# Transformer layer: attention, gated side branch and gated feed-forward by Strassen products

A Trainium2 kernel in Tile, and a series of changes to it. Each change is traced through the code, then its result is given.

The kernel cuts fp32 operands into an F32R high part and a low remainder with `split` (a ScalarE copy, then a VectorE subtract), and multiplies them on TensorE in Strassen-style products, mostly of 512-column blocks. Work tiles come from pools by tag, for example `raw` with 3 slots, `hi` with 4 and `lo` with 3. The pair loop over `PAIRS` accumulates the S2, S3 and A22 products in `b1s[i]` and the S1 and S4 products in `b3s[i]`, and `e_norm(i)` then normalises two row tiles. The feed-forward part leaves gated activations in slots of `um`, and `y_sums` forms seven operands per pair and stores them in `a_dram` for the down projection. Tracked dependencies between the accesses to each tile order the engines and the DMAs.

## The inputs

The reference program's inputs, by name, type and shape:

~~~text
x: float32 [1, 1024, 1024]
norm_mix_pre: float32 [1, 1024]
norm_mix_post: float32 [1, 1024]
w_in: float32 [1, 1024, 5128]
b_f: float32 [1, 8]
conv_w: float32 [1, 3, 512]
w_branch: float32 [1, 2, 512, 1024]
w_out: float32 [1, 1024, 1024]
norm_ffn_pre: float32 [1, 1024]
norm_ffn_post: float32 [1, 1024]
w_gate_up: float32 [1, 1024, 5632]
w_down: float32 [1, 2816, 1024]
~~~

## The kernel

This version passes the check below. Parts that the changes do not touch are left out, as marked.

~~~python
from collections import defaultdict, deque
from contextlib import ExitStack
from types import SimpleNamespace
import concourse.bass as bass
import concourse.tile as tile
from concourse import mybir
from concourse.masks import make_identity, make_upper_triangular
from concourse._compat import with_exitstack
F32 = mybir.dt.float32
F32R = mybir.dt.float32r
AF = mybir.ActivationFunctionType
ALU = mybir.AluOpType
PSUM = bass.MemoryType.PSUM
DRAM = bass.MemoryType.DRAM
P = 128
S = 1024
D = 1024
KT = D // P
ST = S // P
NC = 512
H = 8
HD = 64
AW = 512
FH = 2816
NF = FH // P
NK = NF // 2
NG = (NK + 1) // 2
EPS = 1e-6
BIG = 1e30
C_Q, C_K, C_V = 0, 512, 1024
C_GB, C_GC, C_HC = 1544, 2056, 2568
C_GATE_C, C_GATE_A = 3080, 4104
VF = AW + H
HV = VF // 2
TAIL = 4
NPRE = 11
# ... lines 37 to 55 left out
):
# ... lines 57 to 60 left out
        def __init__(self, name):
            self.name, self.engine = name, getattr(bass_nc, name)
# ... lines 63 to 79 left out
    def pool(name, bufs=1, side="left", space=None):
# ... lines 81 to 89 left out
        return stack.enter_context(tc.tile_pool(**kw)), stack.close
    def f32(ap):
        return ap.bitcast(F32)
    def add(o, a, b):
        nc.vector.tensor_tensor(o, a, b, op=ALU.add)
    def sub(o, a, b):
        nc.vector.tensor_tensor(o, a, b, op=ALU.subtract)
    def mul(o, a, b):
        nc.vector.tensor_tensor(o, a, b, op=ALU.mult)
    def pinned(call, *names):
        was, strict[0] = strict[0], names
        call()
        strict[0] = was
    def ahead(call, by=80):
        with tc.high_priority(offset=by):
            call()
    def copy(o, a):
        nc.scalar.activation(o, a, AF.Copy)
    def split(hi, lo, src):
        copy(hi, src)
        sub(lo, src, f32(hi))
# ... lines 111 to 118 left out
    stat.tile([P, 56], F32, name="pad", bufs=1)
    dpool, _ = pool("dram", space=DRAM)
    c_dram = dpool.tile([H, S], F32, name="c_dram")
    v_dram = dpool.tile([S, AW], F32, name="v_dram")
    x2_dram = dpool.tile([S, D], F32, name="x2_dram")
    qk_dram = [dpool.tile([2, P, S], F32, name=f"qk_dram{j}") for j in range(4)]
    ya_dram = [dpool.tile([P, S], F32, name=f"ya_dram{m}") for m in range(4)]
    a_dram = {
        o: [dpool.tile([2, P, NC], F32, name=f"a_dram{o}{g}") for g in range(NG)]
        for o in ("A11", "A12", "A22", "S1", "S2", "S3", "S4")
    }
    pre_dram = [dpool.tile([2, P, NC], F32, name=f"pre_dram{f}") for f in range(NPRE)]
    ri_dram = [dpool.tile([2, S], F32, name=f"ri_dram{j}") for j in range(4)]
    wo_dram = dpool.tile([7, 4, P, 2, NC], F32, name="wo_dram")
    wb_dram = dpool.tile([7, 2, P, 2, NC], F32, name="wb_dram")
    sg_dram = [dpool.tile([2, P, S], F32, name=f"sg_dram{d}") for d in range(8)]
    cw = cpool.tile([P, 4, 4], F32, name="cw")[:, :3, :]
    bf = cpool.tile([P, 2 * H], F32, name="bf")[:, :H]
    ff = cpool.tile([P, ST, H], F32, name="ff")
    ident = cpool.tile([P, P], F32, name="ident")
    make_identity(bass_nc, ident)
    tri = cpool.tile([P, P], F32, name="tri")
    make_upper_triangular(bass_nc, tri)
    ones = cpool.tile([P, P], F32, name="ones")
    nc.vector.memset(ones, 1.0)
    mask = cpool.tile([P, P], F32, name="mask")
    def bcast_row(row, p, by=None, **kw):
        g = p.tile([P, row.shape[-1]], F32, **kw)
        (by or nc.sync).dma_start(g, row.partition_broadcast(P))
        return g
    def st_tile(name, w=1):
        return stat.tile([P, w], F32, tag=name, name=name)
    def rms_scale(ssq, rest=None, tile_=st_tile, w=1):
        return rms_finish(*rms_root(ssq, rest, tile_, w), tile_, w)
# ... lines 153 to 173 left out
    def z_tile(name, dt=F32, w=S):
        return zp.tile([P, S], dt, tag="z", name=name, bufs=2)[:, :w]
    h_pool, h_close = pool("h1", side="right")
    def h_pair(name, shape):
        return [h_pool.tile(shape, F32R, name=f"{name}{t}") for t in "hl"]
# ... lines 179 to 185 left out
    ap.tile([P, 32], F32, name="pad")
# ... lines 187 to 189 left out
    def load_x(st):
        xt = ax.tile([P, D], F32, tag="x", name="xt", bufs=3)
# ... lines 192 to 194 left out
    def vf_tile(tag="vf", dt=F32):
        return ap.tile([P, VF + 8], dt, tag=tag, name=tag, bufs=6)[:, :VF]
    def wv_tile():
        k = len(wrs)
        wrs.append(
            ax.tile([P, VF], F32, tag="wr", name="wr", bufs=4) if k < 4 else vf_tile()
        )
    def load_wv(k):
        nc.sync.dma_start(wrs[k], win[k * P : (k + 1) * P, C_V : C_V + VF])
    strict[0] = engines
    ap.tile([P, D], F32, tag="hn", name="room", bufs=2)
# ... lines 206 to 208 left out
    gm = ax.tile([P, D], F32, name="gm")
# ... lines 210 to 222 left out
    wvh, wvl = (
        av.tile([P, KT, 2, HV + 12], F32R, name=n)[:, :, :, :HV] for n in ("wvh", "wvl")
    )
    spin = psa.tile([P, 4, P], F32, tag="mm", name="spin")
    for _ in range(33):
        nc.tensor.transpose(spin[:, 0, :], ident, ident)
    def split_wv(k, halves="hl"):
        wr = wrs[k].rearrange("p (n c) -> p n c", n=2)
        if "h" in halves:
# ... lines 232 to 234 left out
    def norm_sum(st):
        xt = xq.popleft()
        hn = ap.tile([P, D], F32, tag="hn", name="hn", bufs=2)
# ... lines 238 to 248 left out
    def norm(st):
        xt, hn, ssq = norm_sum(st)
        return norm_rest(st, xt, hn, rms_scale(ssq))
    hraw = ah.tile([P, KT, NC], F32, name="hraw")
    def turned(hn, q):
        tp = psa.tile([P, 4, P], F32, tag="mm", name="tp")
# ... lines 255 to 261 left out
        def rest():
            for q in range(2):
                copy(hraw[:, 4 * q : 4 * q + 4, ss], tps[q])
# ... lines 265 to 292 left out
    def w0_tiles():
        return [
            w0.tile([P, KT, P], dt, tag=n, name=n, bufs=1)
            for n, dt in (("r0", F32), ("h0", F32R), ("l0", F32R))
        ]
    PASSES = dict(hh=(0, wvh), lh=(1, wvh), hl=(0, wvl))
    def v_bank():
        return psa.tile([P, 2, NC], F32, tag="pv", name="pv", bufs=2)
# ... lines 301 to 307 left out
    def v_out(st, pv):
        vs = av.tile([P, VF + 8], F32, tag="vs", name="vs", bufs=2)[:, :VF]
# ... lines 310 to 327 left out
    def high(op, tp):
        copy(op[0], tp)
    def low(op, tp):
        sub(op[1], tp, f32(op[0]))
    def norm_halves():
        xt = xq.popleft()
        hn = ap.tile([P, D], F32, tag="hn", name="hn", bufs=2)
# ... lines 335 to 363 left out
    def v0(k, which, **kw):
        v_mm(pv0, op0, k, which, **kw)
# ... lines 366 to 395 left out
    def v1(k, which, **kw):
        v_mm(pv1, op1, k, which, **kw)
# ... lines 398 to 422 left out
    for st in range(2, ST):
# ... lines 424 to 441 left out
        if st + 1 == ST:
            strict[0] = ("vector", "scalar")
        v_tile(st, ops, rest if st + 1 == ST else None)
        if 4 <= st < ST - 1:
            rest()
        if st > 2:
            strict[0] = ()
    ah_close()
    av_close()
# ... lines 451 to 453 left out
    def flat(t):
        return t.rearrange("p a b -> p (a b)")
    def kblk(t):
        return t.rearrange("p (a b) -> p a b", b=P)
    def wtile(tag, bufs, dt=F32, shape=(P, KT, P)):
        return wpool.tile(list(shape), dt, tag=tag, name=tag, bufs=bufs)
    def raw_t():
        return wtile("raw", 3)
    def hi_t():
        return wtile("hi", 4, F32R)
    def lo_t():
        return wtile("lo", 3, F32R)
    def s4_t():
        return wtile("s4", 1, F32, (P, 4, P))
    def s4h_t():
        return wtile("s4h", 2, F32R, (P, 4, P))
    def s4l_t():
        return wtile("s4l", 2, F32R, (P, 4, P))
    def kmaj(src):
        return src.rearrange("(k p) m -> p k m", p=P)
    LO, UP = slice(0, 4), slice(4, 8)
    def prep_first(src1, there=None):
        if there is None:
            r1 = raw_t()
            nc.sync.dma_start(r1, kmaj(src1))
            h1, l1 = hi_t(), lo_t()
            split(h1, l1, r1)
        else:
            r1, h1, l1 = there
        return dict(A11=(h1[:, LO], l1[:, LO]), A12=(h1[:, UP], l1[:, UP])), r1
    def prep_rest(src2, r1, behind=False, keep=None):
        r2 = raw_t()
        nc.sync.dma_start(r2, kmaj(src2))
        a11, a12, a21, a22 = r1[:, LO], r1[:, UP], r2[:, LO], r2[:, UP]
        sx = wtile("sx", 1)
        s2, s3 = sx[:, LO], sx[:, UP]
        (pinned if behind else lambda call, _: call())(lambda: sub(s3, a11, a21), "vector")
        s1 = a21
        add(s1, a21, a22)
# ... lines 493 to 497 left out
        ops = dict(
            S2=(hx[:, LO], lx[:, LO]), S3=(hx[:, UP], lx[:, UP]),
            S1=(h2[:, LO], l2[:, LO]), A22=(h2[:, UP], l2[:, UP]),
        )
        s4 = a12 if keep == "there" else s4_t()
        sub(s4, a12, s2)
        if keep:
            return {**ops, "S4": s4, "raw": r1}
        h4, l4 = s4h_t(), s4l_t()
        split(h4, l4, s4)
        return {**ops, "S4": (h4, l4)}
    def prep_pair(src1, src2):
        w, r1 = prep_first(src1)
        return {**w, **prep_rest(src2, r1)}
    def prep_rest_alone(src1, src2):
        r1 = raw_t()
        nc.sync.dma_start(r1, kmaj(src1))
        return prep_rest(src2, r1, True)
    def bank(psp, name):
        return psp.tile([P, NC], F32, tag="mm", name=name)
    def prod(ps, w, b, first):
        (ah, al), (bh, bl) = w, b
        kw = {} if first else dict(skip_group_check=True)
        for k in range(4):
            mm3(
                ps,
                (ah[:, k, :], al[:, k, :]),
                (bh[:, k, :], bl[:, k, :]),
                first and k == 0,
                k == 3,
                **kw,
            )
    def t_(tmp, name):
        return tmp.tile([P, NC], F32, tag=name, name=name)
# ... lines 532 to 540 left out
    def strassen(w, hb, psp, tmp, p1=None, mid=None):
        b1 = None
        if p1 is None:
            b1 = bank(psp, "b1")
            prod(b1, w["A11"], hb[B11], True)
            p1 = t_(tmp, "c21")
            copy(p1, b1)
        b2, b3 = bank(psp, "b2"), bank(psp, "b3")
        prod(b2, w["S2"], hb[T2], True)
        c12 = t_(tmp, "c12")
        add(c12, p1, b2)
        prod(b3, w["S1"], hb[T1], True)
        c22 = t_(tmp, "c22")
        add(c22, p1, b3)
        if b1 is not None:
            prod(b1, w["A12"], hb[B21], False)
        prod(b2, w["S3"], hb[T3], False)
        add(c22, c22, b2)
        if mid is not None:
            mid()
        prod(b3, w["S4"], hb[B22], False)
        add(c12, c12, b3)
        prod(b2, w["A22"], hb[T4], False)
        c21 = p1
        add(c21, p1, b2)
        return b1, c12, c21, c22
    class Pairs:
        def __init__(self, srcs, prep=None):
            self.srcs = deque(srcs)
            self.q = deque()
            self.prep = prep or prep_pair
        def more(self):
            if self.srcs and len(self.q) < 2:
                self.q.append(self.prep(*self.srcs.popleft()))
        def get(self, more=True):
            while more and len(self.q) < 2 and self.srcs:
                self.more()
            return self.q.popleft()
# ... lines 579 to 582 left out
    def wcols(c0):
        return win[:, c0 : c0 + P]
# ... lines 585 to 594 left out
        def ft(name):
            return tmp[names.index(name)]
# ... lines 597 to 618 left out
    def forget_store(logf, pre):
# ... lines 620 to 622 left out
        cs_ = t0_.tile([P, H, ST], F32, name="cs_")
        copy(cs_, cps.rearrange("p s h -> p h s"))
        return cs_
    def forget_turn(cs_):
        ctp = bank(psm, "ctp")[:, :P]
        nc.tensor.transpose(ctp[: H * ST, :], cs_.rearrange("p h s -> p (h s)"), ident)
        cT = t0_.tile([H * ST, P], F32, tag="cT", name="cT")
        copy(cT, ctp[: H * ST, :])
        nc.gpsimd.dma_start(c_dram.rearrange("h (s p) -> (h s) p", p=P), cT)
    def cb_of(j, e, again=False):
        key = j, e, again
        if key not in cbs:
            p = t1 if j % 2 and not again else t0_
            by = nc.sync if j else nc.gpsimd
            cbs[key] = bcast_row(c_dram[2 * j + e], p, by, tag="cb", name="cb", bufs=2)
        return cbs[key]
    cbs, qks, stacks, vs_, rsums = {}, {}, {}, {}, {}
    def k_load(j):
        kl = flat(lo_t()) if j % 2 else z_tile("kl", F32R)
        nc.sync.dma_start(f32(kl), qk_dram[j][1])
        qks[j] = [None, kl]
    def q_load(j):
        qks[j][0] = flat(raw_t()) if j else z_tile("q0")
        nc.sync.dma_start(qks[j][0], qk_dram[j][0])
    def qk_tiles(j):
        stacks[j] = flat(hi_t()), flat(lo_t()), flat(hi_t()), qks[j][1]
# ... lines 649 to 659 left out
    def load_v(j):
        if j:
            t = t1.tile([P, ST, P], F32, tag="v", name="v", bufs=2)
# ... lines 663 to 668 left out
    def qk(j, i):
# ... lines 670 to 672 left out
        sps = [pss.tile([P, 2, NC], F32, tag="S", name="sp", bufs=2) for _ in range(1 + wide)]
# ... lines 674 to 690 left out
    def row_of(j, i, e):
        return cb_of(j, e, j == 3 and i > 3)
# ... lines 693 to 697 left out
    def p_tile(t, e):
        if (t, e) not in ps_:
            if t == 1:
                ps_[t, e] = flat(wtile("sx", 1) if e else raw_t())
            else:
                ps_[t, e] = (t1 if t % 2 else t0_).tile([P, S], F32, tag="p", name="pt", bufs=2)
        return ps_[t, e]
    def p_cols(t, i, e):
        o = sum(x + 1 for x in steps[t][1] if x > i) * P
        return p_tile(t, e)[:, o : o + (i + 1) * P]
# ... lines 708 to 732 left out
    def turn_bank(t, e, half, engine, at_=None):
# ... lines 734 to 737 left out
        if (t, e) not in ptTs:
            ptTs[t, e] = (
                t1.tile([P, ST, P], F32, tag="pT", name="ptT", bufs=6)
# ... lines 741 to 743 left out
        if at_ is None:
            tps = pss.tile([P, 4, P], F32, tag="T", name="tps", bufs=2)
# ... lines 746 to 760 left out
    NU = len(steps)
    sps, nms, ps_, ptTs = {}, {}, {}, {}
    def step_qk(t):
        j, rows_ = steps[t]
        if j not in rsums:
            rsums[j] = t0_.tile([P, 4 * ST], F32, tag="rsum", name="rsum", bufs=2)[:, : 2 * ST]
        for i in rows_:
            sps[t, i] = qk(j, i)
    def last_pair(w):
        ma, mb = (pst.tile([P, NC], F32, tag=t, name=t) for t in ("ma", "mb"))
        def pr(ps, a, b, first):
            prod(ps, w[a], h1b[b], first)
# ... lines 773 to 837 left out
    def wb_load(n):
        kk, c = divmod(n, 4)
        if c == 0:
            wrows[:] = [t0_.tile([P, S], F32, tag="p", name="br", bufs=2) for _ in range(2)]
            for row, t in zip((kk, 2 + kk), wrows):
                pinned(
                    lambda: nc.sync.dma_start(t, w_branch[0, 1][row * P : (row + 1) * P, :]),
                    "sync",
                )
# ... lines 847 to 849 left out
        h, l = (t0_.tile([P, S], F32R, tag="cb", name=x, bufs=2) for x in ("bh", "bl"))
# ... lines 851 to 871 left out
    side = defaultdict(list)
    def do(f, *args):
        return lambda: f(*args)
    WB_AT = (2, 3, 4, 5, 7, 8, 10, 11)
    zts = {}
    h1b = [hB11, hB21, hB22]
    for hh, hl in (hT12, hT34):
        h1b += [(hh[:, b], hl[:, b]) for b in range(2)]
    for ij, (kind, j, _, _) in enumerate(jobs):
        work = side.pop(ij, [])
        def mid():
            for cut, _ in work:
                pinned(cut, "vector", "scalar")
        if ij == 2:
            logf_pre = forget_sums()
        if ij == 4:
            cs_ = forget_store(*logf_pre)
        if ij == 5:
            forget_turn(cs_)
        if ij < 2:
            if ij == 0:
                r1 = raw_t()
                nc.sync.dma_start(r1, kmaj(wcols(jobs[1][2])))
                t0_.tile([P, S], F32, tag="p", name="room", bufs=2)
                h1, l1 = (
                    kblk(t0_.tile([P, S], F32R, tag="cb", name=n, bufs=2)) for n in ("h1", "l1")
                )
                split(h1, l1, r1)
                heads = [prep_first(None, t) for t in ((r0, h0, l0), (r1, h1, l1))]
                for _ in range(2):
                    bank(psm, "spare")
                strict[0] = ("tensor", "scalar")
                firsts = strassen_firsts([w for w, _ in heads], h1b, psm, pp)
                strict[0] = ()
            (w, r1), (c11, p1) = heads[ij], firsts[ij]
            w = {**w, **prep_rest(wcols(jobs[ij][3]), r1)}
            if ij == 1:
                pairs.q.append(pairs.prep(*pairs.srcs.popleft()))
            _, c12, c21, c22 = strassen(w, h1b, psm, pp, p1, mid)
        elif ij < len(jobs) - 1:
            if ij == 12:
                k_load(0)
                q_load(0)
            w = pairs.get()
            if ij in (12, 13):
                cb_of(0, ij - 12)
            c11, c12, c21, c22 = strassen(w, h1b, psm, pp, None, mid)
        else:
            w = pairs.get()
            psm_close()
            strict[0] = engines
            pss, pss_close = pool("pss", space=PSUM)
            c11, c12, c21, c22 = last_pair(w)
        if kind == "qk":
            so = pp.tile([P, NC], F32, tag="so", name="so")
# ... lines 927 to 929 left out
        elif kind == "z":
            zt = z_tile("zt")
            mul(zt[:, n1], c21, c11)
            mul(zt[:, n2], c12, c22)
            zts[j] = zt
        elif kind == "gb":
            for m, parts in ((j, (c11, c12)), (j + 1, (c21, c22))):
                zt = zts.pop(m)
                for n in range(2):
                    o = n * NC
                    ot = pp.tile([P, NC], F32, tag="so", name="ot")
# ... lines 941 to 943 left out
                    for t in (1, 0):
# ... lines 945 to 950 left out
                        )
                    yt = ot if parts[n] is c11 else parts[n]
                    mul(yt, ot, parts[n])
                    nc.gpsimd.dma_start(ya_dram[m][:, o : o + NC], yt)
        else:
            so = c11
            strict[0] = ()
            if ij < len(jobs) - 1:
                so = pp.tile([P, NC], F32, tag="so", name="so")
# ... lines 960 to 974 left out
    um = um_pool.tile([P, KT, S], F32, name="um")
    yb_pool, yb_close = pool("yb", side="right")
    yb = yb_pool.tile([P, 4, S], F32, tag="yb", name="yb", bufs=1)
    tp_, tp_close = pool("att3")
    def halves_of(n):
        return [
            tp_.tile([P, 4, NC], F32R, tag=f"y{t}{n}", name=f"y{t}{n}", bufs=1) for t in "hl"
        ]
    ya2 = [halves_of(n) for n in range(2)]
    def sg_tile():
        return tp_.tile([P, NC], F32, tag="sg", name="sg", bufs=4)
# ... lines 986 to 995 left out
    def halve(hi, lo, src):
        copy(hi, src)
        return lambda: sub(lo, src, f32(hi))
    def split_ya(n, m):
        yh, yl = ya2[n]
        return halve(yh[:, m, :], yl[:, m, :], yas.pop((n, m)))
# ... lines 1002 to 1015 left out
    def branch_a(d, n, psp, tag):
        ns = (n1, n2)[n]
        ps = psp.tile([P, NC], F32, tag=tag, name="pba")
# ... lines 1019 to 1025 left out
    FILL = [(d, n) for n in range(2) for d in range(2)]
    FILL += [(d, n) for d in range(2, 6) for n in range(2)] + [(6, 0)]
    def filler():
        for d, n in FILL:
            yield from branch_a(d, n, pst, "mb")
    invs, rbs = {}, {}
    def inverse(j):
        invs[j] = st_tile("ri", 2 * ST)
        nc.vector.reciprocal(invs[j], rsums[j])
    def inverse_rows(j, psp, tag, bufs=1):
        tr = psp.tile([P, 4, P], F32, tag=tag, name="tr", bufs=bufs)[: 2 * ST, 0, :]
        nc.tensor.transpose(tr, invs[j], ident)
        def drain():
            rT = t0_.tile([H * ST, P], F32, tag="cT", name="rT")[: 2 * ST]
# ... lines 1040 to 1044 left out
            rb = rbs[j] = tp_.tile([P, S], F32, tag="rb", name="rb", bufs=1)
# ... lines 1046 to 1051 left out
    def pv_pair(t):
        j, rows_ = steps[t]
        k0 = 0
        for i in rows_:
            if i % 4 == 3:
                po[0] = pst.tile([P, 4, P], F32, tag="ma", name="po")
# ... lines 1058 to 1072 left out
    def divide(j, n):
        ns = (n1, n2)[n]
        mul(yb[:, j, ns], yb[:, j, ns], rbs[j][:, ns])
# ... lines 1076 to 1084 left out
    def khalf(t):
        return t.rearrange("p (k a) b -> p k (a b)", k=2)
# ... lines 1087 to 1098 left out
    def cut_b11():
        tb[B11] = tuple(khalf(wtile("raw", 3, F32R)) for _ in range(2))
        return halve(*tb[B11], yb11)
    def form_t1():
        sub(yb11, yb12, yb11)
    def cut_t1():
        tb[T1] = khalf(wtile("raw", 3, F32R)), khalf(wtile("sx", 1, F32R))
        return halve(*tb[T1], yb11)
# ... lines 1107 to 1144 left out
    for t in range(2, NU + 2):
# ... lines 1146 to 1162 left out
        if t == NU:
            lasts = []
            for e, engines in enumerate((("ACT", "DVE"), ("DVE", "ACT"))):
                two = pss.tile([P, 2, NC], F32, tag="S", name="tps2", bufs=2)
# ... lines 1167 to 1213 left out
        for f in lows + muls + at.pop(t, []):
            f()
    assert not at and not cuts and next(fill, None) is None, (at, cuts)
    pss_close()
    pst_close()
    psm, psm_close = pool("psm2", 8, space=PSUM)
    t1_close()
    wx, wx_close = pool("wx", side="right")
    def x_tile(n, p=None):
        if n == 3:
            p, tag = yb_pool, "yb"
        else:
            p, tag = p or wx, f"x{n}"
        return p.tile([P, 2, 4, NC], F32R, tag=tag, name=f"x{n}", bufs=1)
    def both(t):
        return t[:, 0], t[:, 1]
    wo = [None] * 7
    def load_wo(o, k):
        nc.sync.dma_start(f32(wo[o][:, :, k, :]), wo_dram[o, k])
    PAIRS = ST // 2
    firsts, s3 = [None] * PAIRS, [None] * PAIRS
    def blocks(i):
        a, b = (slice(t * P, (t + 1) * P) for t in (2 * i, 2 * i + 1))
        return um[:, LO, a], um[:, UP, a], um[:, LO, b], um[:, UP, b]
    def first_ops(i, th, tl):
        a = slice(2 * i * P, (2 * i + 1) * P)
        if i % 2:
            split(th, tl, um[:, :, a])
            firsts[i] = dict(A11=(th[:, LO], tl[:, LO]), A12=(th[:, UP], tl[:, UP]))
        else:
            firsts[i] = {}
            if i:
                th, tl = ((t[:, LO], t[:, UP]) for t in (th, tl))
            for o, src, h, l in zip(("A11", "A12"), blocks(i), th, tl):
                split(h, l, src)
                firsts[i][o] = h, l
    def kept_halves(t):
        return t[:, n1], t[:, n2]
    def minus(i, o, a, b, op=ALU.subtract):
        e = nc.vector if i else nc.gpsimd
        e.tensor_tensor(o, a, b, op=op)
    def sums(i, t):
# ... lines 1256 to 1260 left out
        minus(i, a12, a12, a11)
    wo[B11], wo[B21] = x_tile(0), x_tile(1)
    temps = wx.tile([P, 8, NC], F32, tag="x2", name="temps", bufs=1)
    p_s = [
        x for _ in range(2) for x in kept_halves(t0_.tile([P, S], F32, tag="cb", name="p_s", bufs=2))
    ]
    v_s, u_s = ([temps[:, 4 * i + u, :] for u in range(4)] for i in range(2))
    def gate(d, ns, sg=None):
        sg = sg_tile() if sg is None else sg
        nc.sync.dma_start(sg, sg_dram[d][1, :, ns])
        return sg
    def prod_b(ps, o, u, b, first):
        (wh, wl), (bh, bl) = wb[o], tb[b]
        kw = {} if first else dict(skip_group_check=True)
        for k in range(2):
# ... lines 1276 to 1279 left out
            )
    def merge(d, ns, t, c, sg):
        if d == KT - 1:
            nc.scalar.activation(sg, sg, AF.Sigmoid)
# ... lines 1284 to 1302 left out
    pbanks = [psm.tile([P, NC], F32, tag="mm", name="pbp") for _ in range(4)]
# ... lines 1304 to 1319 left out
    tb[B21] = tuple(
        t0_.tile([P, S], F32R, tag="p", name="b21", bufs=2).rearrange("p (k c) -> p k c", k=2)
# ... lines 1322 to 1326 left out
    vbanks = [psm.tile([P, NC], F32, tag="mm", name="pbv") for _ in range(4)]
# ... lines 1328 to 1388 left out
    def st2(name, bufs=2):
        return ep.tile([P, 2], F32, tag=name, name=name, bufs=bufs)
    def scale2(ssq):
        return rms_scale(ssq, None, lambda n, w: st2(n), 2)
    def square(src, acc):
        junk = ep.tile([P, NC], F32, tag="junk", name="junk")
        nc.scalar.activation(junk, src, AF.Square, accum_out=acc)
# ... lines 1396 to 1399 left out
    for i in range(1, PAIRS):
        sums(i, ep.tile([P, 4, P], F32, name="s3") if i == 3 else sx[:, 4 * i - 4 : 4 * i])
    strict[0] = ()
    def load_xt(st):
        xt = ep.tile([P, D], F32, name="xt") if st % 3 == 2 else z_tile("xt")
        nc.gpsimd.dma_start(xt, x2d[st * P : (st + 1) * P, :])
        return xt
# ... lines 1407 to 1411 left out
    def first(i):
        b1s[i] = pk.tile([P, NC], F32, tag="p1", name="p1")
        prod(b1s[i], firsts[i]["A11"], wob[B11], True)
        t = raw_t() if i < 3 else ep.tile([P, KT, P], F32, name="keep")
# ... lines 1416 to 1422 left out
    def rest_ops(i):
        a = slice(2 * i * P, (2 * i + 1) * P)
        b = slice((2 * i + 1) * P, (2 * i + 2) * P)
        hx, lx = hi_t(), lo_t()
        split(hx[:, LO], lx[:, LO], um[:, LO, a])
        h1, l1 = hi_t(), lo_t()
        split(h1, l1, um[:, :, b])
        split(hx[:, UP], lx[:, UP], s3[i])
        h4, l4 = s4h_t(), s4l_t()
        split(h4, l4, um[:, UP, a])
        return dict(
            S2=(hx[:, LO], lx[:, LO]), S3=(hx[:, UP], lx[:, UP]),
            S1=(h1[:, LO], l1[:, LO]), A22=(h1[:, UP], l1[:, UP]),
            S4=(h4, l4),
        )
    def p_s2(i):
        prod(b1s[i], rests[i]["S2"], wob[T2], False)
        copy(keeps[i][:, n2], b1s[i])
    def p_s1(i):
        b3s[i] = bank(psm, "b3")
        prod(b3s[i], rests[i]["S1"], wob[T1], True)
    def p_s3(i):
        prod(b1s[i], rests[i]["S3"], wob[T3], False)
        c22s[i] = t_(fe, "c22")
        def keep():
            copy(c22s[i], b1s[i])
            add(c22s[i], c22s[i], b3s[i])
        ahead(keep)
        square(c22s[i], qbs[i][:, 1:2])
    def p_s4(i):
        prod(b3s[i], rests[i]["S4"], wob[B22], False)
        add(keeps[i][:, n2], keeps[i][:, n2], b3s[i])
        square(keeps[i][:, n2], qbs[i][:, 0:1])
    def p_a22(i):
        prod(b1s[i], rests[i]["A22"], wob[T4], False)
        square(b1s[i], qas[i][:, 1:2])
    def e_norm(i):
        qa = qas[i]
        add(qa, qa, qbs[i])
        rs = scale2(qa)
        tt = keeps[i], ep.tile([P, D], F32, tag="t", name="tt", bufs=1)
        xp = [xts.popleft() for _ in range(2)]
        ssq = st2("ssq")
        for e, parts in enumerate(
            (((slice(0, D), keeps[i]),), ((n1, b1s[i]), (n2, c22s[i])))
        ):
            for ns, c in parts:
                nc.vector.scalar_tensor_tensor(
                    tt[e][:, ns], c, rs[:, e : e + 1], gpo[:, ns], op0=ALU.mult, op1=ALU.mult
                )
            add(xp[e], xp[e], tt[e])
            rows_ = slice((2 * i + e) * P, (2 * i + e + 1) * P)
            nc.gpsimd.dma_start(x2_dram[rows_, :], xp[e])
            nc.scalar.activation(tt[e], xp[e], AF.Square, accum_out=ssq[:, e : e + 1])
        rs = scale2(ssq)
        for e in range(2):
            nc.vector.scalar_tensor_tensor(
                tt[e], xp[e], rs[:, e : e + 1], gpr, op0=ALU.mult, op1=ALU.mult
            )
            if 2 * i + 3 + e < ST:
                xts.append(load_xt(2 * i + 3 + e))
        turned.append(tt)
    def e_turn(i, tiles=(0, 1), halves=(0, 1)):
        for e in tiles:
            st = 2 * i + e
            ss = slice(st * P, (st + 1) * P)
            for q in halves:
                tp = psm.tile([P, 4, P], F32, tag="mm", name="tp")
                def turns():
                    for k in range(4):
                        kt = 4 * q + k
                        nc.tensor.transpose(
                            tp[:, k, :], turned[i][e][:, kt * P : (kt + 1) * P], ident
                        )
                pinned(turns, "tensor")
                ahead(lambda: copy(um[:, 4 * q : 4 * q + 4, ss], tp))
    for step in (first, second):
        step(0)
# ... lines 1501 to 1506 left out
    for k in range(4):
        load_wo(B22, k)
    def f_src(f):
        return wgu[:, f * P : (f + 1) * P], wgu[:, FH + f * P : FH + (f + 1) * P]
    FIRSTS = [*range(2, NPRE), 0, 1]
    begun, kept = {}, {}
    def f_begin(n, b1, p1):
        f = FIRSTS[n]
        w, _ = prep_first(f_src(f)[0])
        prod(b1, w["A11"], hb[B11], True)
        pinned(lambda: copy(p1, b1), *(("scalar",) if n >= 8 else ()))
        if f > 1:
            nc.gpsimd.dma_start(pre_dram[f][0], p1)
        begun[n] = w, b1, p1
    def f_end(n, c11):
        f = FIRSTS[n]
        w, b1, p1 = begun.pop(n)
        prod(b1, w["A12"], hb[B21], False)
        copy(c11, b1)
        if f > 1:
            nc.gpsimd.dma_start(pre_dram[f][1], c11)
        else:
            kept[f] = p1, c11
    h2b11 = x_tile(1)
    hb = [both(h2b11)]
    def half_split(b, i):
        ss = slice(2 * i * P, (2 * i + 2) * P)
        split(hb[b][0][:, :, ss], hb[b][1][:, :, ss], um[:, (LO, UP)[b], ss])
    def h2_sums(sl):
        a = slice(sl * P, (sl + 1) * P)
        b = slice(NC + sl * P, NC + (sl + 1) * P)
        b11, b12 = um[:, 0:4, a], um[:, 0:4, b]
        b21, b22 = um[:, 4:8, a], um[:, 4:8, b]
        u, w = wtile("sx", 1), kblk(z_tile("w"))
        sub(u[:, LO], b12, b11)
        sub(u[:, UP], b22, u[:, LO])
        sub(w[:, LO], b22, b12)
        sub(w[:, UP], b21, u[:, UP])
        for o, t in ((T2, u[:, UP]), (T1, u[:, LO]), (T3, w[:, LO]), (T4, w[:, UP])):
            split(hb[o][0][:, :, a], hb[o][1][:, :, a], t)
    rests = [rest_ops(0)]
    strict[0] = ("tensor",)
    p_s2(0)
    p_s1(0)
    for i in range(PAIRS):
# ... lines 1552 to 1554 left out
            p_s1(i)
        p_s3(i)
        if i > 1:
            e_turn(i - 2, (0,))
        if i + 1 < PAIRS:
            p_s2(i + 1)
        if i > 1:
            e_turn(i - 2, (1,), (0,))
        if i == 3:
            p_a22(i)
        if i > 1:
            e_turn(i - 2, (1,), (1,))
            half_split(B11, i - 2)
        if i == 2:
            hb.append(both(x_tile(2)))
        if i > 1:
            half_split(B21, i - 2)
        for p_ in ((p_a22, p_s4), (p_s4, p_a22), (p_s4, p_a22), (p_s4,))[i]:
            p_(i)
        e_norm(i)
    hb.append(None)
    hb += [both(x_tile(n, p)) for n, p in ((0, wx), (3, wx), (4, wy), (5, wy))]
    sx = flat(wtile("sx", 1))
    early = [sx[:, n1], sx[:, n2], t_(fe, "c22"), t_(fe, "c22")]
    def begin_early(f):
        if f == 2:
            raw_t()
        f_begin(f, pk.tile([P, NC], F32, tag="p1", name="b1"), early[f])
    def end_early(f):
        f_end(f, flat(s4_t()))
    strict[0] = ()
    begin_early(0)
    e_turn(2)
    begin_early(1)
    end_early(0)
    begin_early(2)
    end_early(1)
    begin_early(3)
    e_turn(3)
    end_early(2)
    end_early(3)
# ... lines 1596 to 1602 left out
    hch = hc_pool.tile([P, 4, NC], F32R, name="hch")
    hcl = hc_pool.tile([P, 4, NC], F32R, name="hcl")
    hb[B22] = hch, hcl
    def first_tile(n, name, slot):
        f = FIRSTS[n]
        return um[:, slot, (n1, n2)[f]] if f < 2 else t_(fp, name)
    for n in range(4, NPRE + 1):
# ... lines 1610 to 1615 left out
        if n == 8:
            for sl in range(4):
                a = slice(sl * P, (sl + 1) * P)
                b = slice(NC + sl * P, NC + (sl + 1) * P)
                pinned(lambda: split(hch[:, :, a], hcl[:, :, a], um[:, UP, b]), "scalar")
    wd = wdn.rearrange("(k h p) d -> h p k d", h=2, p=P)
    def pairs_of(t):
        return flat(t).rearrange("p (a b) -> p a b", a=2)
    def y_base(k):
        return 4 * (k % 2) if k < 4 else 0
    def y_slot(f):
        return um[:, y_base(f // 2) + f % 2, :]
    def y_sums(k):
        y1, y2 = y_slot(2 * k), y_slot(2 * k + 1)
        u = um[:, y_base(k) + 2 : y_base(k) + 4, :].rearrange(
            "p a (b c) -> p (a b) c", b=2
        )
        ops = dict(A11=y1[:, n1], A12=y2[:, n1], A22=y2[:, n2])
        ops |= {f"S{n + 1}": u[:, n] for n in range(4)}
        add(ops["S1"], y1[:, n2], ops["A22"])
        sub(ops["S3"], ops["A11"], y1[:, n2])
        sub(ops["S2"], ops["S1"], ops["A11"])
        sub(ops["S4"], ops["A12"], ops["S2"])
        for o, t in ops.items():
            nc.gpsimd.dma_start(a_dram[o][k // 2][k % 2], t)
    def gated(f, ns, g, u, t=None):
        y = y_slot(f)[:, ns]
        t = y if t is None else t[:, ns]
        nc.scalar.activation(t, g, AF.Sigmoid)
        mul(t, t, g)
        mul(y, t, u)
    class Later:
        slots = dict(c21=4, c12=5, c22=6)
        def __init__(self):
            self.count = dict.fromkeys(self.slots, 0)
        def tile(self, shape, dt, tag, name):
            self.count[tag] += 1
            return um[:, self.slots[tag], (n1, n2)[self.count[tag] % 2]]
    first2, last2 = slice(0, 2), slice(2, 4)
    left, right = slice(0, NC // 2), slice(NC // 2, NC)
    def quarters(t):
        return {B11: t[:, first2, left], B21: t[:, last2, left], B22: t[:, last2, right]}
    def b_level():
        hh, ll = quarters(hch), quarters(hcl)
        b12 = hch[:, first2, right], hcl[:, first2, right]
        room = [um[:, s_, n].rearrange("p (a b) -> p a b", a=2) for s_ in (7, 2) for n in (n1, n2)]
        r1, r2, r3, r4 = room
# ... lines 1663 to 1665 left out
        t2h, t2l, t3h, t3l, t4h, t4l = (
            t2.tile([P, 2, NC // 2], F32R, name=f"t2{n}{x}") for n in range(3) for x in "hl"
        )
        sub(r1, h12, h[B11])
        sub(r3, l12, l[B11])
        add(r1, r1, r3)
        sub(r2, h[B22], r1)
# ... lines 1673 to 1704 left out
    def prod2(ps, o, b, first=False):
        (ah, al), (bh, bl) = o, b
        for k in range(2):
            mm3(
                ps, (ah[:, k, :], al[:, k, :]), (bh[:, k, :], bl[:, k, :]),
                first and k == 0, k == 1, skip_group_check=True,
            )
# ... lines 1712 to 1720 left out
    class Block:
        def __init__(self, f, w):
            self.f, self.w = f, w
# ... lines 1724 to 1735 left out
        def a12(self):
            prod(self.b1, self.w["A12"], hb[B21], False)
# ... lines 1738 to 1740 left out
        def a22(self):
            prod(self.b2, self.w["A22"], hb[T4], False)
            add(self.p1, self.p1, self.b2)
            gated(self.f, n1, self.b1, self.p1)
        def end(self):
            gated(self.f, n2, self.c12, self.c22)
    def two_blocks(x, y, w2, more):
        tq = um[:, 7, n1]
        for step in (x.a11, x.s2, x.s1, x.a12, x.s3):
            step()
        more()
        for step in (y.a11, x.a22, y.s2, y.s1, y.a12, y.s3):
            step()
        zb_ = bank(psm, "zb")
        prod2(zb_[:, right], w2["S1"], hb2[T1], True)
        prod2(zb_[:, left], w2["A11"], hb2[B11])
        copy(tq[:, left], zb_[:, left])
        prod2(x.b3[:, left], w2["A12"], hb2[B21])
        prod2(x.b3[:, right], w2["S4"], hb2[B22])
        add(x.c12, x.c12, x.b3)
        prod2(y.b3[:, left], w2["A22"], hb2[T4])
        add(y.c12, y.c12, y.b3)
        prod2(zb_[:, left], w2["S2"], hb2[T2])
        copy(tq[:, right], zb_[:, left])
        y.a22()
        prod2(zb_[:, left], w2["S3"], hb2[T3])
        def ends():
            add(x.c12, x.c12, tq)
            for b in (x, y):
                add(b.c12[:, right], b.c12[:, right], zb_[:, right])
            for n in (left, right):
                add(y.c12[:, n], y.c12[:, n], zb_[:, left])
            x.end()
            y.end()
        return ends
    def down_first():
        ra, rb = pairs_of(raw_t()), pairs_of(raw_t())
        nc.sync.dma_start(ra, a_dram["A11"][0].rearrange("k p c -> p k c"))
        nc.sync.dma_start(rb, wd[0][:, 0:2, n1])
        ops = [(pairs_of(hi_t()), pairs_of(lo_t())) for _ in range(2)]
        split(*ops[0], ra)
        split(*ops[1], rb)
        return ops
    rest = Pairs([f_src(f) for f in range(NPRE)], prep_rest_alone)
    for _ in range(2):
        rest.more()
    for f in range(NPRE):
        if f in kept:
            p1, g1 = kept[f]
        else:
            p1 = t_(fp, "c21")
            nc.gpsimd.dma_start(p1, pre_dram[f][0])
            g1 = z_tile("c11", w=NC)
            nc.gpsimd.dma_start(g1, pre_dram[f][1])
        _, g2, u1_, u2 = strassen(rest.get(False), hb, psm, fp, p1, rest.more)
        if f == NPRE - 1:
            lone = prep_pair(*f_src(NPRE))
        sgs = z_tile("sgf")
        gated(f, n1, g1, u1_, sgs)
        gated(f, n2, g2, u2, sgs)
        if f % 2:
            y_sums(f // 2)
    fp_close()
    t2, t2_close = pool("t2")
    later = Later()
    even = prep_even(NPRE + 1)
    g1, g2, u1_, u2 = strassen(lone, hb, psm, later)
    gated(NPRE, n1, g1, u1_)
    gated(NPRE, n2, g2, u2)
    ahead_of = {}
    for f in range(NPRE + 1, NF, 2):
        odd, w2 = prep_odd(f + 1, even)
        if f == NPRE + 1:
            hb2 = b_level()
            y_sums(NPRE // 2)
        x, y = Block(f, even), Block(f + 1, odd)
        def more():
            if f + 2 < NF:
                ahead_of["even"] = prep_even(f + 2)
            else:
                ahead_of["down"] = down_first()
        strict[0] = ("tensor",)
        ends = two_blocks(x, y, w2, more)
        strict[0] = ()
        even = ahead_of.get("even")
        if f + 2 < NF:
            ends()
            y_sums(f // 2)
    down0 = ahead_of["down"]
    t2_close()
    hc_close()
# ... lines 1832 to 1835 left out
    gfo = gp.tile([P, D], F32, name="gfo")
    tl = [gp.tile([P, 2, NC], F32, name=f"tl{g}") for g in range(NG)]
    gp.tile([P, D], F32, tag="x2", name="room", bufs=4)
    gp.tile([P, 2, NC], F32, tag="graw", name="room", bufs=4)
    tk = [gp.tile([P, 2, NC], F32, name=f"tk{g}") for g in range(NG)]
    count = {"raw": 0, "ops": 1}
    SETS = TAIL
    def cut(t, g):
        return t[:, : min(2, NK - 2 * g)]
    def g_tile(tag, bufs, dt=F32):
        return gp.tile([P, 2, NC], dt, tag=tag, name=tag, bufs=bufs)
# ... lines 1847 to 1866 left out
    def moving(o, g):
# ... lines 1868 to 1890 left out
        return l if o == "T3" else k, None
    def prep_down(a, b, g):
        ra = cut(d_raw(), g)
        nc.sync.dma_start(
            ra, a_dram[a][g].rearrange("k p c -> p k c")[:, : min(2, NK - 2 * g)]
        )
        rb, then = moving(b, g)
        ha, hb_ = d_ops()
        ha, hb_ = (tuple(cut(t, g) for t in x) for x in (ha, hb_))
        split(*ha, ra)
        split(*hb_, rb)
        if then is not None:
            then()
        return ha, hb_
# ... lines 1905 to 1914 left out
    def banks():
        return [bank(psm, "pd") for _ in range(4)]
# ... lines 1917 to 1924 left out
    def product(acc, first, done, tail=1, between=None):
        for g in range(NG - tail):
            ops = get_down()
            for k in range(min(2, NK - 2 * g)):
                for sl in range(4):
                    at = 2 * g + k
                    down(acc, ops, k, sl, first and at == 0, at == NK - 1, first)
            if between and g < 4:
                between(g)
        if between:
            for g in range(NG - tail, 4):
                between(g)
        late = [(g, get_down()) for g in range(NG - tail, NG)]
        for sl in range(4):
            for g, ops in late:
                for k in range(min(2, NK - 2 * g)):
                    down(acc, ops, k, sl, False, 2 * g + k == NK - 1, first)
            done(sl)
    def quarter(slot):
        return [um[:, slot + sl // 2, (sl % 2) * NC : (sl % 2 + 1) * NC] for sl in range(4)]
    p1, c22, c11, c12 = (quarter(s_) for s_ in (4, 6, 0, 2))
    def wide(name, w=4):
        return gp.tile([P, w], F32, name=name)
    sums = {n: wide(f"sum_{n}") for n in ("c11", "c12", "c22", "c21", "both", "rest", "neg")}
    wide("pad", 72)
    def sq_scale(o, c, key, sl):
        junk = gp.tile([P, NC], F32, tag="junk", name="junk", bufs=2)
        nc.scalar.activation(junk, c, AF.Square, accum_out=sums[key][:, sl : sl + 1])
        mul(o, c, gfo[:, n1 if key in ("c11", "c21") else n2])
    def load_x2(tile_):
        xt = gp.tile([P, D], F32, tag="x2", name="x2t", bufs=4)
        nc.sync.dma_start(xt, x2_dram[tile_ * P : (tile_ + 1) * P, :])
        return xt
    def finish(tile_, xt, rs, parts):
        for ns, c in parts:
            nc.vector.scalar_tensor_tensor(c, c, rs, xt[:, ns], op0=ALU.mult, op1=ALU.add)
            nc.sync.dma_start(o2d[tile_ * P : (tile_ + 1) * P, ns], c)
    rs0, xts0 = [], []
    def rows_0(sl):
# ... lines 1964 to 1979 left out
    def last(sl):
        sq_scale(p1[sl], xb[sl], "c21", sl)
        one = slice(sl, sl + 1)
        rs = rms_scale(sums["c21"][:, one], [sums[n][:, one] for n in ("rest", "neg")])
        finish(4 + sl, xts1[sl], rs, ((n2, c22[sl]), (n1, p1[sl])))
    def to(dst, how, *src):
        return lambda sl: how(dst[sl], *(t[sl] for t in src))
    strict[0] = ("sync", "scalar", "vector")
    ready.extend(prep_down(*jobs_d.popleft()) for _ in range(2))
    ends()
    y_sums(NK - 1)
    strict[0] = ()
    xb = banks()
    product(xb, True, to(p1, copy, xb))
    nc.sync.dma_start(gfo, norm_ffn_post[0].partition_broadcast(P))
# ... lines 1995 to 1998 left out
    product(
        zb, False, to(c12, copy, zb),
        between=lambda sl: sq_scale(c11[sl], c11[sl], "c11", sl),
    )
    product(xb, False, to(c12, add, c12, xb))
# ... lines 2004 to 2009 left out
_INS = [
# ... lines 2011 to 2013 left out
_OUTS = [((1, S, D), "float32")]
def kernel(**inputs):
# ... lines 2016 to 2024 left out
    for name in _INS:
        a = _np.ascontiguousarray(inputs[name])
        arrays[f"in_{name}_dram"] = a
        args.append(
            nc.dram_tensor(
# ... lines 2030 to 2032 left out
    for i, (shape, dtype) in enumerate(_OUTS):
        dt = _mybir.dt.from_np(_np.dtype(dtype))
        args.append(nc.dram_tensor(f"out_{i}_dram", shape, dt, kind="ExternalOutput").ap())
# ... lines 2036 to 2040 left out
~~~

## The check

Each version is built for the chip and then run in the instruction-level simulator with its race detector on. The run must end, and the outputs must be finite and agree with the reference within bounds. A version can fail by a data race (a PSUM bank conflict among them), a semaphore race, a deadlock, NaN or inf, wrong values, a read of memory that it has not written, or a refusal by the build. The simulator fills memory that was never written with NaN and refuses most reads of bytes that still belong to an earlier tile. Tile gives a tile its slot at its first write; tiles of one tag take their slots in the order in which the code first writes them, while other ready work may be reordered; a deadlock over slots is found when the kernel is built.

## Change 1, to the kernel above

~~~diff
--- before.py
+++ after.py
@@ -472,7 +472,7 @@
     def kmaj(src):
         return src.rearrange("(k p) m -> p k m", p=P)
     LO, UP = slice(0, 4), slice(4, 8)
-    def prep_first(src1, there=None):
+    def prep_first(src1, there=None, parts=(slice(0, KT),)):
         if there is None:
             r1 = raw_t()
             nc.sync.dma_start(r1, kmaj(src1))
@@ -1482,11 +1482,11 @@
             if 2 * i + 3 + e < ST:
                 xts.append(load_xt(2 * i + 3 + e))
         turned.append(tt)
-    def e_turn(i, tiles=(0, 1), halves=(0, 1)):
+    def e_turn(i, tiles=(0, 1)):
         for e in tiles:
             st = 2 * i + e
             ss = slice(st * P, (st + 1) * P)
-            for q in halves:
+            for q in range(2):
                 tp = psm.tile([P, 4, P], F32, tag="mm", name="tp")
                 def turns():
                     for k in range(4):
@@ -1512,7 +1512,7 @@
     begun, kept = {}, {}
     def f_begin(n, b1, p1):
         f = FIRSTS[n]
-        w, _ = prep_first(f_src(f)[0])
+        w, _ = prep_first(f_src(f)[0], parts=(LO, UP) if n == 0 else (slice(0, KT),))
         prod(b1, w["A11"], hb[B11], True)
         pinned(lambda: copy(p1, b1), *(("scalar",) if n >= 8 else ()))
         if f > 1:
@@ -1559,17 +1559,13 @@
         if i + 1 < PAIRS:
             p_s2(i + 1)
         if i > 1:
-            e_turn(i - 2, (1,), (0,))
-        if i == 3:
-            p_a22(i)
-        if i > 1:
-            e_turn(i - 2, (1,), (1,))
+            e_turn(i - 2, (1,))
             half_split(B11, i - 2)
         if i == 2:
             hb.append(both(x_tile(2)))
         if i > 1:
             half_split(B21, i - 2)
-        for p_ in ((p_a22, p_s4), (p_s4, p_a22), (p_s4, p_a22), (p_s4,))[i]:
+        for p_ in (p_s4, p_a22) if 0 < i < 3 else (p_a22, p_s4):
             p_(i)
         e_norm(i)
     hb.append(None)
~~~

The change adds an unused `parts` argument to `prep_first`, drops `halves` from `e_turn`, and issues `p_a22(3)` after both turned halves and the `half_split` calls, just before `p_s4(3)`. Two things are to be checked: whether `b1s[3]` and `qas[3][:, 1:2]` are complete before `e_norm(3)` reads them, and whether `prep_first` still splits all of `r1` for every value of `parts`.

`p_a22(i)` adds the last product to the bank with `prod(b1s[i], rests[i]["A22"], wob[T4], False)` and fills the second column with `square(b1s[i], qas[i][:, 1:2])`. The new selection gives `(p_a22, p_s4)` for `i` 0 and 3 and `(p_s4, p_a22)` for 1 and 2, so both functions run once in each of the four iterations. `e_norm(i)` stands after them. Its `add(qa, qa, qbs[i])` and its read of `b1s[i]` come later in the trace than these writes, and the tracked read-after-write dependencies make them wait.

The call now stands behind `e_turn(1, (1,))`, `half_split(B11, 1)` and `half_split(B21, 1)`. These read `turned[1]` and `um` and write `mm` banks, `um` and `hb`. None takes a value or a slot from `p_a22(3)`, so the move closes no circle.

The body of `prep_first` never reads `parts`. `split(h1, l1, r1)` covers all `KT` = 8 blocks whether the caller passes `(LO, UP)` or one slice, so A11 and A12 are complete.

Verdict: it passes the check.

Result: the version passed the check.

## Change 2, on top of change 1

~~~diff
--- before.py
+++ after.py
@@ -477,7 +477,8 @@
             r1 = raw_t()
             nc.sync.dma_start(r1, kmaj(src1))
             h1, l1 = hi_t(), lo_t()
-            split(h1, l1, r1)
+            for c in parts:
+                split(h1[:, c], l1[:, c], r1[:, c])
         else:
             r1, h1, l1 = there
         return dict(A11=(h1[:, LO], l1[:, LO]), A12=(h1[:, UP], l1[:, UP])), r1
~~~

The change makes `prep_first` split `r1` slice by slice over `parts`, which gives two splits, `LO` and `UP`, in `f_begin(0)` and one elsewhere. Two things are to be checked: whether the slices in `parts` cover every block of `h1` and `l1` that the A11 and A12 products read, and whether the `hi` and `lo` slots are still first written in an order that can be satisfied.

`LO, UP = slice(0, 4), slice(4, 8)`, and `KT` is 8. In `f_begin(0)` the loop therefore issues two copies and two subtracts, for blocks 0 to 3 and then 4 to 7. Every other caller that reaches this branch gets `slice(0, KT)`, one pair over all 8 blocks. `prod(b1, w["A11"], hb[B11], True)` reads blocks 0 to 3, and `f_end` reads blocks 4 to 7 through `w["A12"]`. Each block has one write to `h1` and one to `l1` earlier in the trace, and each subtract reads the same slice of `h1` that its copy wrote.

A call still creates one `hi` tile and one `lo` tile. `h1` takes its slot at the first copy and `l1` at the first subtract, so the order of first writes within each tag stays that of the calls.

The `UP` pair writes tiles that already hold slots and reads `r1`, whose load comes from DRAM. It waits for no further slot, so `r1` is released after the last subtract, with no circle through `raw`, `hi` or `lo`.

Verdict: it passes the check.

Result: the version passed the check.

## Change 3, on top of change 1

~~~diff
--- before.py
+++ after.py
@@ -472,7 +472,7 @@
     def kmaj(src):
         return src.rearrange("(k p) m -> p k m", p=P)
     LO, UP = slice(0, 4), slice(4, 8)
-    def prep_first(src1, there=None, parts=(slice(0, KT),)):
+    def prep_first(src1, there=None):
         if there is None:
             r1 = raw_t()
             nc.sync.dma_start(r1, kmaj(src1))
@@ -872,7 +872,7 @@
     side = defaultdict(list)
     def do(f, *args):
         return lambda: f(*args)
-    WB_AT = (2, 3, 4, 5, 7, 8, 10, 11)
+    WB_AT = (2, 3, 4, 5, 10, 11, 12, 13)
     zts = {}
     h1b = [hB11, hB21, hB22]
     for hh, hl in (hT12, hT34):
@@ -913,8 +913,9 @@
                 k_load(0)
                 q_load(0)
             w = pairs.get()
-            if ij in (12, 13):
-                cb_of(0, ij - 12)
+            if ij == 14:
+                cb_of(0, 0)
+                cb_of(0, 1)
             c11, c12, c21, c22 = strassen(w, h1b, psm, pp, None, mid)
         else:
             w = pairs.get()
@@ -1237,13 +1238,11 @@
         return um[:, LO, a], um[:, UP, a], um[:, LO, b], um[:, UP, b]
     def first_ops(i, th, tl):
         a = slice(2 * i * P, (2 * i + 1) * P)
-        if i % 2:
+        if i:
             split(th, tl, um[:, :, a])
             firsts[i] = dict(A11=(th[:, LO], tl[:, LO]), A12=(th[:, UP], tl[:, UP]))
         else:
             firsts[i] = {}
-            if i:
-                th, tl = ((t[:, LO], t[:, UP]) for t in (th, tl))
             for o, src, h, l in zip(("A11", "A12"), blocks(i), th, tl):
                 split(h, l, src)
                 firsts[i][o] = h, l
@@ -1482,8 +1481,8 @@
             if 2 * i + 3 + e < ST:
                 xts.append(load_xt(2 * i + 3 + e))
         turned.append(tt)
-    def e_turn(i, tiles=(0, 1)):
-        for e in tiles:
+    def e_turn(i):
+        for e in range(2):
             st = 2 * i + e
             ss = slice(st * P, (st + 1) * P)
             for q in range(2):
@@ -1512,7 +1511,7 @@
     begun, kept = {}, {}
     def f_begin(n, b1, p1):
         f = FIRSTS[n]
-        w, _ = prep_first(f_src(f)[0], parts=(LO, UP) if n == 0 else (slice(0, KT),))
+        w, _ = prep_first(f_src(f)[0])
         prod(b1, w["A11"], hb[B11], True)
         pinned(lambda: copy(p1, b1), *(("scalar",) if n >= 8 else ()))
         if f > 1:
@@ -1545,7 +1544,6 @@
         for o, t in ((T2, u[:, UP]), (T1, u[:, LO]), (T3, w[:, LO]), (T4, w[:, UP])):
             split(hb[o][0][:, :, a], hb[o][1][:, :, a], t)
     rests = [rest_ops(0)]
-    strict[0] = ("tensor",)
     p_s2(0)
     p_s1(0)
     for i in range(PAIRS):
@@ -1555,17 +1553,15 @@
             p_s1(i)
         p_s3(i)
         if i > 1:
-            e_turn(i - 2, (0,))
+            e_turn(i - 2)
+            half_split(B11, i - 2)
         if i + 1 < PAIRS:
             p_s2(i + 1)
-        if i > 1:
-            e_turn(i - 2, (1,))
-            half_split(B11, i - 2)
         if i == 2:
             hb.append(both(x_tile(2)))
         if i > 1:
             half_split(B21, i - 2)
-        for p_ in (p_s4, p_a22) if 0 < i < 3 else (p_a22, p_s4):
+        for p_ in ((p_a22, p_s4), (p_s4, p_a22), (p_s4, p_a22), (p_s4,))[i]:
             p_(i)
         e_norm(i)
     hb.append(None)
@@ -1634,12 +1630,11 @@
         sub(ops["S4"], ops["A12"], ops["S2"])
         for o, t in ops.items():
             nc.gpsimd.dma_start(a_dram[o][k // 2][k % 2], t)
-    def gated(f, ns, g, u, t=None):
+    def gated(f, ns, g, u):
         y = y_slot(f)[:, ns]
-        t = y if t is None else t[:, ns]
-        nc.scalar.activation(t, g, AF.Sigmoid)
-        mul(t, t, g)
-        mul(y, t, u)
+        nc.scalar.activation(y, g, AF.Sigmoid)
+        mul(y, y, g)
+        mul(y, y, u)
     class Later:
         slots = dict(c21=4, c12=5, c22=6)
         def __init__(self):
@@ -1758,17 +1753,15 @@
         add(y.c12, y.c12, y.b3)
         prod2(zb_[:, left], w2["S2"], hb2[T2])
         copy(tq[:, right], zb_[:, left])
+        add(x.c12, x.c12, tq)
+        add(x.c12[:, right], x.c12[:, right], zb_[:, right])
+        x.end()
         y.a22()
         prod2(zb_[:, left], w2["S3"], hb2[T3])
-        def ends():
-            add(x.c12, x.c12, tq)
-            for b in (x, y):
-                add(b.c12[:, right], b.c12[:, right], zb_[:, right])
-            for n in (left, right):
-                add(y.c12[:, n], y.c12[:, n], zb_[:, left])
-            x.end()
-            y.end()
-        return ends
+        for n in (left, right):
+            add(y.c12[:, n], y.c12[:, n], zb_[:, left])
+        add(y.c12[:, right], y.c12[:, right], zb_[:, right])
+        y.end()
     def down_first():
         ra, rb = pairs_of(raw_t()), pairs_of(raw_t())
         nc.sync.dma_start(ra, a_dram["A11"][0].rearrange("k p c -> p k c"))
@@ -1791,9 +1784,8 @@
         _, g2, u1_, u2 = strassen(rest.get(False), hb, psm, fp, p1, rest.more)
         if f == NPRE - 1:
             lone = prep_pair(*f_src(NPRE))
-        sgs = z_tile("sgf")
-        gated(f, n1, g1, u1_, sgs)
-        gated(f, n2, g2, u2, sgs)
+        gated(f, n1, g1, u1_)
+        gated(f, n2, g2, u2)
         if f % 2:
             y_sums(f // 2)
     fp_close()
@@ -1816,12 +1808,10 @@
             else:
                 ahead_of["down"] = down_first()
         strict[0] = ("tensor",)
-        ends = two_blocks(x, y, w2, more)
+        two_blocks(x, y, w2, more)
         strict[0] = ()
         even = ahead_of.get("even")
-        if f + 2 < NF:
-            ends()
-            y_sums(f // 2)
+        y_sums(f // 2)
     down0 = ahead_of["down"]
     t2_close()
     hc_close()
@@ -1980,11 +1970,7 @@
         finish(4 + sl, xts1[sl], rs, ((n2, c22[sl]), (n1, p1[sl])))
     def to(dst, how, *src):
         return lambda sl: how(dst[sl], *(t[sl] for t in src))
-    strict[0] = ("sync", "scalar", "vector")
-    ready.extend(prep_down(*jobs_d.popleft()) for _ in range(2))
-    ends()
-    y_sums(NK - 1)
-    strict[0] = ()
+    pinned(lambda: ready.extend(prep_down(*jobs_d.popleft()) for _ in range(2)), "sync")
     xb = banks()
     product(xb, True, to(p1, copy, xb))
     nc.sync.dma_start(gfo, norm_ffn_post[0].partition_broadcast(P))
~~~

The change moves `WB_AT` and `cb_of`, reorders the pair loop without tensor pinning, gates in place, inlines `ends`, and simplifies `first_ops`, `e_turn` and `prep_first`. Two things are to be checked: whether `wb_load`'s `bh` and `bl` release both `cb` slots before `cb_of` needs them, and whether `p_a22` runs for every `i`, filling `b1s[i]` and `qas[i][:, 1:2]` before `e_norm(i)`.

`wb_load` takes `bh` and `bl` as two tiles of tag `cb` in `t0_`, with `bufs=2`. `cb_of(0, e)` uses the same tag in `t0_`, since `j` is 0. The largest index in `WB_AT` is now 13, and both rows are asked for at `ij == 14`. By these indices no row falls between a `bh` and its `bl`.

The new tuple's entry for `i` = 3 is `(p_s4,)`, and no other call of `p_a22` stands in the printed loop. So `p_a22` runs for 0, 1 and 2 only. `p_s4(3)` writes `keeps[3][:, n2]` and `qbs[3][:, 0:1]`, while `square(b1s[i], qas[i][:, 1:2])`, the printed write of that `qa` column, is never issued for 3. `e_norm(3)` opens with `add(qa, qa, qbs[i])`, which reads both columns.

The second column's bytes were never written by this tile and still belong to an earlier one, so the simulator refuses the read. A chip would scale rows with leftovers. `b1s[3]` also lacks the A22 product, a wrong value, but its read in `e_norm(3)` needs `rs`, computed from `qa`, so the `qa` read is met first.

Verdict: it reads memory that it has not written, or goes out of bounds.

Result: the version read memory that it had not written, or went out of bounds.

~~~text
RuntimeError: Attempt to read data for sbuf tensor qa_6107 (id: 824) accessed memory that's potentially conflicting with
  - yh0_5703 (line 982, id: 773)
~~~

## Change 4, on top of change 1

~~~diff
--- before.py
+++ after.py
@@ -472,7 +472,7 @@
     def kmaj(src):
         return src.rearrange("(k p) m -> p k m", p=P)
     LO, UP = slice(0, 4), slice(4, 8)
-    def prep_first(src1, there=None, parts=(slice(0, KT),)):
+    def prep_first(src1, there=None):
         if there is None:
             r1 = raw_t()
             nc.sync.dma_start(r1, kmaj(src1))
@@ -1512,7 +1512,7 @@
     begun, kept = {}, {}
     def f_begin(n, b1, p1):
         f = FIRSTS[n]
-        w, _ = prep_first(f_src(f)[0], parts=(LO, UP) if n == 0 else (slice(0, KT),))
+        w, _ = prep_first(f_src(f)[0])
         prod(b1, w["A11"], hb[B11], True)
         pinned(lambda: copy(p1, b1), *(("scalar",) if n >= 8 else ()))
         if f > 1:
@@ -1565,7 +1565,7 @@
             hb.append(both(x_tile(2)))
         if i > 1:
             half_split(B21, i - 2)
-        for p_ in (p_s4, p_a22) if 0 < i < 3 else (p_a22, p_s4):
+        for p_ in (p_s4, p_a22) if i else (p_a22, p_s4):
             p_(i)
         e_norm(i)
     hb.append(None)
~~~

The change removes the unused `parts` argument and, in the last iteration of the pair loop, issues `p_s4(3)` before `p_a22(3)`. Two things are to be checked: whether `keep` has read the S3 sum in `b1s[3]` before `p_a22(3)` accumulates into that bank, and whether `keeps[3]`, `qbs[3]` and `qas[3]` are all complete before `e_norm(3)` reads them.

`p_s3(3)` accumulates S3 into `b1s[3]`, and `keep` then issues `copy(c22s[i], b1s[i])` and `add(c22s[i], c22s[i], b3s[i])`. Both are traced inside `p_s3`, before either remaining product; `ahead` changes only priority. The A22 product that writes `b1s[3]` thus carries a write-after-read dependency on the copy, and the S4 product that writes `b3s[3]` carries one on the add. The two products use different banks and different operands, so neither order feeds one from the other.

For `i` = 3 the pair is now `(p_s4, p_a22)`, the order that 1 and 2 already use. `p_s4` completes `keeps[3][:, n2]` and writes `qbs[3][:, 0:1]`; `p_s3` has issued the write of `qbs[3][:, 1:2]`; `p_a22` writes `qas[3][:, 1:2]` from the finished bank. All precede `e_norm(3)` in the trace, so its reads wait for them.

`prep_first` never read `parts`, so removing the argument leaves `split(h1, l1, r1)` over all 8 blocks. Each moved call asks for one slot, for the `junk` tile of its `square`; nothing reads `junk`, so that slot is free again when the square that holds it has ended. Everything else they wait for is traced ahead of them.

Verdict: it passes the check.

Result: the version passed the check.

## Change 5, on top of change 4

~~~diff
--- before.py
+++ after.py
@@ -1816,12 +1816,10 @@
             else:
                 ahead_of["down"] = down_first()
         strict[0] = ("tensor",)
-        ends = two_blocks(x, y, w2, more)
+        two_blocks(x, y, w2, more)
         strict[0] = ()
         even = ahead_of.get("even")
-        if f + 2 < NF:
-            ends()
-            y_sums(f // 2)
+        y_sums(f // 2)
     down0 = ahead_of["down"]
     t2_close()
     hc_close()
@@ -1980,11 +1978,7 @@
         finish(4 + sl, xts1[sl], rs, ((n2, c22[sl]), (n1, p1[sl])))
     def to(dst, how, *src):
         return lambda sl: how(dst[sl], *(t[sl] for t in src))
-    strict[0] = ("sync", "scalar", "vector")
-    ready.extend(prep_down(*jobs_d.popleft()) for _ in range(2))
-    ends()
-    y_sums(NK - 1)
-    strict[0] = ()
+    pinned(lambda: ready.extend(prep_down(*jobs_d.popleft()) for _ in range(2)), "sync")
     xb = banks()
     product(xb, True, to(p1, copy, xb))
     nc.sync.dma_start(gfo, norm_ffn_post[0].partition_broadcast(P))
~~~

The change calls `two_blocks` as a plain statement, runs `y_sums` for every pair inside the loop, and pins only sync around the first two `prep_down` calls. Two things are to be checked: whether the adds and `end` calls defined in `ends` execute for each pair before `y_sums(f // 2)` reads `y_slot`, and whether `a_dram` is written before each `prep_down` reads it.

`two_blocks` defines `ends` and returns it without calling it. The adds of `tq` and `zb_` into `c12`, and `x.end()` and `y.end()`, stand inside that function. The loop now discards the return value, and the later `ends()` is deleted too, so none of them runs. `Block.end` holds `gated(self.f, n2, self.c12, self.c22)`, which writes the right half of `y_slot`; `a22` gates only `n1`.

The loop takes `f` = 12, 14, 16, 18, 20, pairs 6 to 10. `y_base` is 0 for each, so every pair uses `um` slots 0 and 1. Their `n2` halves were last gated for `f` = 10 and 11, which share those slots. `y_sums` reads them as `y1[:, n2]` and `y2[:, n2]`, and so forms A22, S1, S3 and their dependants from another pair's data in 5 of 11 pairs. The bytes are written and finite, so nothing is refused.

`a_dram` itself is filled: pairs 0 to 4 in the `NPRE` loop, 5 at `f == NPRE + 1`, and 6 to 10 here, all traced before the later `prep_down` calls. The order holds, but the stored operands are stale, and the down projection comes out wrong for tokens 512 to 1023.

Verdict: it gives wrong values.

Result: the version gave wrong values.

~~~text
output 0 (1, 1024, 1024): relative error 3.887e-01 (under 2e-2 is asked for); farthest at (0, 798, 853): -5.4883832931518555 for -0.5351303815841675
~~~
